# A change to a kernel

A Trainium2 kernel in Tile. Each change is traced through the code before it is run; then its result is given, and at the end why.

## The inputs

From the reference program:

~~~python
D_MODEL = 1024
BATCH = 1
SEQ = 512
DEPTH = 2
D_BRANCH = 512
M_HEADS = 4
M_HEAD_DIM = D_BRANCH // M_HEADS
M_CHUNK = 64
M_CONV = 4
R_BLOCKS = 8
R_BLOCK_DIM = D_BRANCH // R_BLOCKS
R_CONV = 4
R_C = 8.0
A_HEADS = 8
A_HEAD_DIM = D_BRANCH // A_HEADS
IDX_HEADS = 8
IDX_DIM = 64
TOPK_MAX = 256
Q_BLOCK = 128
ROPE_THETA = 10000.0
D_FF = 3 * D_MODEL
FFN_CONV = 3
EPS = 1e-6
IN_SPLITS = (
    2 * D_BRANCH,
    D_BRANCH,
    D_BRANCH,
    M_HEADS,
    M_HEADS,
    D_BRANCH,
    D_BRANCH,
    D_BRANCH,
    D_BRANCH,
    D_BRANCH,
    IDX_HEADS * IDX_DIM,
    IDX_DIM,
    IDX_HEADS,
    3 * D_MODEL,
)
N_IN = sum(IN_SPLITS)
CHUNK = 64
D_RWKV = D_MODEL // 2
HEAD_SIZE = 64
N_HEADS = D_RWKV // HEAD_SIZE
D_DECAY_LORA = max(32, int(round(1.8 * D_MODEL ** 0.5 / 32)) * 32)
D_AAA_LORA = max(32, int(round(1.8 * D_MODEL ** 0.5 / 32)) * 32)
D_MV_LORA = max(32, int(round(0.7 * D_MODEL ** 0.5 / 32)) * 32)
D_POOL = D_MODEL // 2
N_MOD = 6 * D_MODEL
def setup_inputs(seed=0):
    out = dict(first_inputs(seed))
    for name, value in second_inputs(seed + 1).items():
        if name != "x":
            out[name + "_2"] = value
    return out
def setup_inputs(seed=0):
    import zlib
    import numpy as np
    out = dict(_drawn_inputs(seed))
    spreads = {}
    factors = {'mlstm_conv_b': 5.5,
     'mlstm_i_bias': 64.0,
     'mlstm_norm': 5.305,
     'rglru_b_a': 44.713,
     'rglru_b_x': 23.775,
     'ffn_conv_b': 3.239,
     'norm_final': 2.729,
     'v_down_2': 2.987,
     'mu_v_2': 7.021,
     'w_up_2': 8.0,
     'a0_2': 8.0,
     'v0_2': 64.0,
     'v_up_2': 2.956,
     'k_k_2': 15.22,
     'k_a_2': 4.192,
     'lnx_g_2': 10.987,
     'lnx_b_2': 60.595,
     'pool_scale_2': 9.388,
     'norm_ffn': 4.118,
     'norm2_g_2': 3.491}
    for name, (base, spread) in spreads.items():
        noise = np.random.default_rng([zlib.crc32(name.encode()), seed]).standard_normal(out[name].shape)
        drawn = base * np.exp(spread * noise) if base else spread * noise
        out[name] = __import__('jax').numpy.asarray(drawn.astype(out[name].dtype))
    for name, factor in factors.items():
        out[name] = (out[name] * factor).astype(out[name].dtype)
    return out
~~~

## The kernel

This version passes the check below. Parts that the changes do not touch are left out, as marked.

~~~python
from contextlib import ExitStack, contextmanager
import ml_dtypes
import numpy as np
import concourse.bass as bass
import concourse.tile as tile
from concourse import mybir
from concourse._compat import with_exitstack
F32 = mybir.dt.float32
BF16 = mybir.dt.bfloat16
F32R = mybir.dt.float32r
I32 = mybir.dt.int32
ACTF = mybir.ActivationFunctionType
ALU = mybir.AluOpType
S = 512
DM = 1024
KD = 8
DEPTH = 2
MB = 4
NH_M = 4
DFF1 = 3072
DFF2 = 2816
UNIT = 1024
EPS_N = 1e-6
EPS_GN = 64e-5
NEG = -1e30
TOPK = 128
RWC = 64
PW = (2, 4, 8, 16)
EXP_HALF = 0.6065306597126334
OFF1 = {}
_o = 0
for _n, _w in (("qk", 1024), ("mv", 512), ("mo", 512), ("mi", 4), ("mf", 4), ("rx", 512), ("rg", 512),
               ("aq", 512), ("ak", 512), ("av", 512), ("qi", 512), ("ki", 64), ("w", 8), ("gates", 3072)):
    OFF1[_n] = (_o, _o + _w)
    _o += _w
def _fm(key, kt, mts):
    gm = UNIT // (kt * 128)
    return [(key, g, kt, min(gm, mts - g * gm) * 128) for g in range((mts + gm - 1) // gm)]
def weight_units():
    u = []
# ... lines 41 to 60 left out
UNITS = weight_units()
UIDX = {(k, g): i for i, (k, g, _, _) in enumerate(UNITS)}
VEC = {}
def _vec_plan():
    n = 0
    def add(key, w):
        nonlocal n
        VEC[key] = (n, n + w)
        n += w
# ... lines 70 to 80 left out
NVEC = _vec_plan()
SMALL = {}
def _small_plan():
    n = 0
    for l in range(DEPTH):
        for k, w in (("wa", 512), ("wx", 512), ("wa2", 512), ("g0", 512), ("gv", 512), ("pw", 512)):
            SMALL[(k, l)] = (n, n + w)
            n += w
    return n
NSMALL = _small_plan()
CST = {}
def _cst_plan(block, items):
    o = 0
    for n, w in items:
        CST[n] = (block, o, o + w)
        o += w
    return o
# ... lines 98 to 101 left out
def consts():
    cs = [np.zeros((128, n), np.float32) for n in (NC0, NC1, NC2, NC3)]
    def put(n, a):
        b, lo, hi = CST[n]
        cs[b][:, lo:hi] = a
    i = np.arange(128)
    eye = np.eye(128, dtype=np.float32)
# ... lines 109 to 129 left out
def pack(inp):
    inp = {k: np.asarray(v) for k, v in inp.items()}
    W = {}
    def fm(key, w):
        k, n = w.shape
        kt = k // 128
        if n % 128:
            w = np.concatenate([w, np.zeros((k, 128 - n % 128), w.dtype)], 1)
            n = w.shape[1]
        gm = UNIT // (kt * 128) * 128
        w = w.reshape(kt, 128, n).transpose(1, 0, 2)
        for g in range((n + gm - 1) // gm):
            W[key, g] = w[:, :, g * gm:(g + 1) * gm].reshape(128, -1)
    vec = np.zeros((128, NVEC), np.float32)
    def pv(key, a):
        lo, hi = VEC[key]
        vec[:, lo:hi] = np.ascontiguousarray(a).reshape(hi - lo, 128).T
    small = np.zeros((128, NSMALL), np.float32)
    def psm(key, a, r0=0):
        lo, hi = SMALL[key]
        small[r0:r0 + a.shape[0], lo:lo + a.shape[1]] = a
    for l in range(DEPTH):
        w = inp["w_in"][l]
        def c1(n):
            return w[:, OFF1[n][0]:OFF1[n][1]]
# ... lines 155 to 190 left out
        for nm, src in (("wa", "rglru_w_a"), ("wx", "rglru_w_x")):
            lo = SMALL[nm, l][0]
            for n in range(8):
                i, e = divmod(n, 2)
                small[64 * e:64 * e + 64, lo + i * 128 + 64 * e:lo + i * 128 + 64 * e + 64] = inp[src][l, n]
        w = inp["w_in_2"][l]
        s1 = w[:, 1536:1664]
# ... lines 198 to 244 left out
    wst = np.zeros((len(UNITS), 128, UNIT), np.float32)
    for i, (k, g, kt, n) in enumerate(UNITS):
        wst[i, :, :kt * n] = W[k, g]
    c0, c1, c2 = consts()
    return {
# ... lines 250 to 262 left out
def kernel_body(ctx: ExitStack, tc: tile.TileContext, aps: dict, out: bass.AP, taps=None, stop=None,
                           start=None):
    nc = tc.nc
    V, A, G, T = nc.vector, nc.scalar, nc.gpsimd, nc.tensor
    taps = taps or {}
    cp = ctx.enter_context(tc.tile_pool(name="cp", bufs=1))
    wp = ctx.enter_context(tc.tile_pool(name="wp", bufs=2))
    sp = ctx.enter_context(tc.tile_pool(name="sp", bufs=4))
    cur = {n: (ctx.enter_context(tc.tile_pool(name="u" + n, bufs=b)), "u") for n, b in (("h", 16), ("v", 4))}
    dp = ctx.enter_context(tc.tile_pool(name="dp", bufs=1, space=bass.MemoryType.DRAM))
    @contextmanager
    def phase(sb, ps):
        with ExitStack() as e:
            new = {k: (e.enter_context(tc.tile_pool(name="u" + k, bufs=n)), "u") for k, n in sb.items()}
            new.update({k: (e.enter_context(tc.tile_pool(name="p" + k, bufs=n, space=bass.MemoryType.PSUM)), "p")
                        for k, n in ps.items()})
            old = dict(cur)
            cur.update(new)
            yield
            cur.clear()
            cur.update(old)
    def first_of(*tags):
        return next(t for t in tags if t in cur)
    def U(name, tag, shape=(128, 512), dt=F32):
        return cur[tag][0].tile(list(shape), dt, name=name, tag="u" + tag)
    def SM(name, n, bufs=4):
        return sp.tile([128, n], F32, name=name, tag=name, bufs=bufs)
    def MX(name, tag="lin"):
        return cur[tag][0].tile([128, 512], F32, name=name, tag="p" + tag)
    def tap(name, tiles):
        if name in taps:
            o = taps[name]
            for i, t in enumerate(tiles):
                nc.scalar.dma_start(o[i], t.bitcast(F32) if t.dtype == F32R else t)
    def endstage(name):
        if stop == name:
            raise Stop()
    cst = {}
    def load_consts(b):
        if b == 0:
            cst[0] = cp.tile([128, NC0], F32, name="cst0")
            A.dma_start(cst[0], aps["c0"])
            return
        t = cp.tile([128, NC2 + NC3 // 2], F32, name=f"cst{b}", tag="cblk")
        n = NC1 if b == 1 else NC2 + NC3 // 2
        A.dma_start(t[:, :n], aps[f"c{b}"])
        cst[b] = t
        if b == 2:
            cst[3] = t[:, NC2:].bitcast(BF16)
    load_consts(0)
    vec = cp.tile([128, NVEC], F32, name="vec")
    A.dma_start(vec, aps["vec"])
    x = [cp.tile([128, S], F32, name=f"x{k}") for k in range(KD)]
    sums2 = cp.tile([128, 2 * S], F32, name="sums")
    sums = [sums2[:, i * S:i * S + S] for i in range(2)]
    for sl in (slice(0, S // 2), slice(S // 2, S)):
        for k in range(KD):
            nc.sync.dma_start(x[k][:, sl], aps["xT"][k * 128:(k + 1) * 128, sl])
    def C(n, lo=0, hi=None):
        k, a, b = CST[n]
        return cst[k][:, a + lo:(b if hi is None else a + hi)]
    def VC(k, l=0):
        a, b = VEC[k, l]
        return vec[:, a:b]
    ident = C("ident")
    def split(src, nm, tag, scale=1.0, ltag=None):
        H = U(nm + "H", tag, dt=F32R)
        L = U(nm + "L", ltag or tag, dt=F32R)
        if isinstance(scale, float) and scale == 1.0:
            A.copy(H, src)
            V.tensor_sub(L, src, H.bitcast(F32))
        else:
            A.activation(H, src, ACTF.Copy if isinstance(scale, float) else ACTF.Identity, bias=0.0, scale=scale)
            V.scalar_tensor_tensor(L, src, scale, H.bitcast(F32), op0=ALU.mult, op1=ALU.subtract)
        return H, L
    def wunit(key, g, tag=None, sub=None):
        sub = sub or V.tensor_tensor
        i = UIDX[key, g]
        _, _, kt, n = UNITS[i]
        w = kt * n
        raw = wp.tile([128, UNIT], F32, name="raw", tag="raw", bufs=3)
        if tag:
            hl = [[U("w" + p, tag, dt=F32R) for _ in range(2)] for p in "hl"]
        else:
            hl = [[wp.tile([128, UNIT // 2], F32R, name="w" + p, tag="w" + p, bufs=5) for _ in range(2)] for p in "hl"]
        cut = list(zip(*hl))
        q = w // len(cut)
        nc.sync.dma_start(raw[:, :w], aps["wst"][i, :, :w])
        with tc.high_priority(offset=300):
            for j, (h, l) in enumerate(cut):
                sl = slice(j * q, (j + 1) * q)
                A.copy(h[:, :q], raw[:, sl])
                sub(l[:, :q], raw[:, sl], h[:, :q].bitcast(F32), op=ALU.subtract)
        kc = kt // len(cut)
        def part(k, c):
            o = slice(k % kc * n + c.start, k % kc * n + c.stop)
            return [t[:, o] for t in cut[k // kc]]
        return part
    HALVES = (slice(0, S // 2), slice(S // 2, S))
    ALL = slice(0, S)
    later = []
    def run_later(n=None):
        if n and later:
            later[0][0] -= n
        while later and (n is None or later[0][0] <= 0):
            later.pop(0)[1]()
    soon = []
    def run_soon():
        while soon:
            soon.pop(0)()
    def lin_fm(*a, **k):
        for _ in lin_steps(*a, **k):
            pass
    def lin_steps(key, mts, hs, evac, first=0, last=0, tag="lin", fine=0):
        kt = len(hs)
        gm = UNIT // (kt * 128)
        units = {}
        spare = first_of("fm", "f", "e")
        def fetch(m, tag):
            if m // gm not in units:
                units[m // gm] = wunit(key, m // gm, tag, G.tensor_tensor if fine else None)
        def part(m, ps, sl, k):
            wh, wl = units[m // gm](k, slice((m % gm) * 128, (m % gm) * 128 + 128))
            for i, (w_, h_) in enumerate(((wh, hs[k][0]), (wh, hs[k][1]), (wl, hs[k][0]))):
                T.matmul(ps[:, sl], w_, h_[:, sl], start=(k == 0 and i == 0), stop=(k == kt - 1 and i == 2))
            run_later(2 if sl is ALL else 1)
        if first:
            ps = [MX("lnt", t) for t in {"at": ("at", "at", "lin", "lin"), "T2": ("T2",) * 3,
                                         "x": ("x", "x", "x", "lin")}[first_of("at", "T2", "x")][:first]]
            for m in range(first):
                fetch(m, spare if m > 1 else None)
            for sl in HALVES:
                for m0 in range(0, first, 2):
                    for k in range(kt):
                        for m in range(m0, min(m0 + 2, first)):
                            part(m, ps[m], sl, k)
                run_later()
            for m in range(first):
                evac(m, ps[m])
                yield True
        for m in range(first, mts - last):
            units = {g: u for g, u in units.items() if g >= m // gm}
            fetch(m, None)
            ps = MX("lnt", tag)
            for k in range(kt):
                part(m, ps, ALL, k)
                if k == 3:
                    run_soon()
                if fine and k % fine == fine - 1 and k < kt - 1:
                    yield False
            evac(m, ps)
            yield True
        for m in range(mts - last, mts):
            fetch(m, spare)
        for sl in HALVES if last else ():
            for m in range(mts - last, mts):
                ps = MX("lnt", tag)
                for k in range(kt):
                    part(m, ps, sl, k)
                evac(m, ps, sl)
                yield True
    def lin_tm(*a, **k):
        for _ in tm_steps(*a, **k):
            pass
    def tm_steps(key, hs, evac, first=0, fine=0):
        pts = []
        def ev(m, ps):
            t = U("vT", "v")
            A.copy(t, ps)
            pts.append(t)
        yield from lin_steps(key, 4, hs, ev, first=first, fine=fine)
        for t in range(4):
            pt = MX("vt")
            for m in range(4):
                T.transpose(pt[:, m * 128:m * 128 + 128], pts[m][:, t * 128:t * 128 + 128], ident)
            evac(t, pt)
            yield
    def rsqrt(v, n, nm):
        y = SM(nm + "y", n)
        t = SM(nm + "t", n)
        V.tensor_scalar(y.bitcast(I32), v.bitcast(I32), -0.5, float(0x5F3759DF), op0=ALU.mult, op1=ALU.add)
        for _ in range(3):
            V.tensor_mul(t, y, y)
            V.scalar_tensor_tensor(t, t, -0.5, v, op0=ALU.mult, op1=ALU.mult)
            V.scalar_tensor_tensor(y, t, 1.5, y, op0=ALU.add, op1=ALU.mult)
        return y
    def square(k, sl=ALL, g=None):
        for acc, sc in ((sums[0], 1.0),) + (((sums[1], g[:, k:k + 1]),) if g is not None else ()):
            if k == 0:
                A.activation(acc[:, sl], x[k][:, sl], ACTF.Square, scale=sc)
                continue
            sq = U("sq", "v")
            A.activation(sq[:, sl], x[k][:, sl], ACTF.Square, scale=sc)
            if k < 4 or sl is HALVES[1]:
                G.tensor_tensor(acc[:, sl], acc[:, sl], sq[:, sl], op=ALU.add)
            else:
                V.tensor_add(acc[:, sl], acc[:, sl], sq[:, sl])
    def bcast(r, dst, sl):
        dg = U("dg", "v", (128, 256))
        for t in range(2):
            V.tensor_scalar(dg[:, t * 128:(t + 1) * 128], ident, r[:, t:t + 1], None, op0=ALU.mult)
        R = MX("R", first_of("pb", "ch", "nm"))
        T.matmul(R[:, sl], C("ones"), dg, start=True, stop=True)
        A.copy(dst[:, sl], R[:, sl])
    def rms_finish(sl, twice=False):
        ms = MX("ms", first_of("pb", "ch", "nm"))
        for t in range(4 if twice else 2):
            o = sl.start + t % 2 * 128
            T.matmul(ms[:, t:t + 1], sums[t // 2][:, o:o + 128], C("ones", 0, 1), start=True, stop=True)
        n = 4 if twice else 2
        v = SM("rmsv", 4, 2)[:, :n]
# ... lines 474 to 485 left out
    def normed(g, shift=None):
        hs = [(U("hH", "h", dt=F32R), U("hL", "h", dt=F32R)) for _ in range(KD)]
        def half(sl):
            for k in range(KD):
                h = U("hn", "v", (128, 256))
                V.scalar_tensor_tensor(h, x[k][:, sl], g[:, k:k + 1], sums[0][:, sl], op0=ALU.mult, op1=ALU.mult)
                H, L = hs[k][0][:, sl], hs[k][1][:, sl]
# ... lines 493 to 498 left out
                else:
                    A.activation(H, h, ACTF.Identity, bias=shift[:, k:k + 1], scale=1.0)
                    V.scalar_tensor_tensor(L, h, shift[:, k:k + 1], H.bitcast(F32), op0=ALU.add, op1=ALU.subtract)
        ready.append(hs)
        return half
    ready = []
    D1, D2, D3, D4 = 5, 11, 14, 10
    def norm_halves(name, l):
# ... lines 507 to 509 left out
        def spread():
            next(st[0])
            half.append(final_norm(VC("fin")) if name == "final" else normed(*gain_shift(name, l)))
            half[0](HALVES[0])
        def spread2():
            next(st[1])
            half[0](HALVES[1])
        def one():
            later.extend([[D1, lambda: next(st[0])], [D2, spread]])
        def other():
            run_later()
            later.extend([[D3, lambda: next(st[1])], [D4, spread2]])
        return one, other
    def gain_shift(name, l):
        if name == "mix1":
            return VC("nmix", l),
        if name == "ffn1":
            return VC("nffn", l),
        if name == "ffn2":
            return gains[l][:, 8:16], mods[l][:, 24:32]
        if l:
            return gains[l][:, 0:8], mods[l][:, 0:8]
        gn = SM("gn", 8, 1)
        V.tensor_mul(gn, gains[l][:, 0:8], VC("nfin"))
        return gn, mods[l][:, 0:8]
    def taps_conv(ps, taps_w, bias, nt, tag="v"):
        y = U("cv", tag)
        A.activation(y, ps, ACTF.Identity, bias=bias, scale=taps_w[nt - 1])
        for d in range(1, nt):
            V.scalar_tensor_tensor(y[:, d:], ps[:, :S - d], taps_w[nt - 1 - d], y[:, d:], op0=ALU.mult, op1=ALU.add)
        return y
    def both(*gens):
        gens = [iter(g_) for g_ in gens]
        while gens:
            for g_ in list(gens):
                if next(g_, gens) is gens:
                    gens.remove(g_)
            yield
    def together(*gens):
        for _ in both(*gens):
            pass
    def lent(gen, n):
        for _ in range(n):
            if next(gen, gen) is gen:
                return
            yield
    def merge(*a):
        for _ in merge_steps(*a):
            pass
    def merge_steps(key_g, key_b, l, hs, ys, merged, tag, ytag, fine=0, done=None):
        yhl = [split(y, "y", ytag, sc) for y, sc in ys]
        gt = []
        def evg(m, ps):
            t = U("gt", tag)
            A.activation(t, ps, ACTF.Tanh, scale=0.5)
            gt.append(t)
        def evb(m, ps):
            if merged[m] is None:
                t = U("mg", tag)
                V.scalar_tensor_tensor(t, gt[m], 1.0, ps, op0=ALU.add, op1=ALU.mult)
                merged[m] = t
            else:
                t = U("mt", tag)
                i = V.scalar_tensor_tensor(t, gt[m], 1.0, ps, op0=ALU.add, op1=ALU.mult)
                G.tensor_tensor(merged[m], merged[m], t, op=ALU.add)
                if done and m:
                    with tc.issue_after(i.ins):
                        done(m - 1)
        sg, sb = lin_steps((key_g, l), 8, hs, evg, fine=fine), lin_steps((key_b, l), 8, yhl, evb, fine=fine)
        for _ in range(8):
            for st in sg, sb:
                while not next(st):
                    yield
                yield
    CS = {}
    def rope_tables():
# ... lines 586 to 599 left out
        MAGIC = 12582912.0
# ... lines 601 to 614 left out
    def rope(q, n, o, ps=None):
        sw = U("sw", "t")
        for i in range(0, n, 32):
            A.dma_start(sw[i:i + 32], q[i ^ 32:(i ^ 32) + 32])
        V.tensor_mul(o[:n], q[:n] if ps is None else ps, CS["c"][:n])
        G.tensor_tensor(sw[:n], sw[:n], CS["s"][:n], op=ALU.mult)
        G.tensor_tensor(o[:n], o[:n], sw[:n], op=ALU.add)
    def rope_ev(lst, nm, tag):
        def ev(m, ps):
            q = U("rq", "t")
            A.copy(q, ps)
            lst.append(U(nm, tag))
            rope(q, 128, lst[m], ps)
        return ev
    def dsa_mask(j, qi, kid, wcol, masks):
        wd = 128 * (j + 1)
        acc = U("sc", "sc")
        for h in range(8):
            e, p = h % 2, h // 2
            ps = MX("is", "pb")
            T.matmul(ps[:, :wd], qi[p][64 * e:64 * e + 64, j * 128:j * 128 + 128], kid[64 * e:64 * e + 64, :wd],
                     start=True, stop=True)
            rl = U("rl", "rl")
            A.activation(rl[:, :wd], ps[:, :wd], ACTF.Relu, scale=64 ** -0.5 * 8 ** -0.5)
            w_ = wcol[:, j, 4 + h:5 + h]
            if h == 0:
                V.tensor_scalar(acc[:, :wd], rl[:, :wd], w_, None, op0=ALU.mult)
            else:
                V.scalar_tensor_tensor(acc[:, :wd], rl[:, :wd], w_, acc[:, :wd], op0=ALU.mult, op1=ALU.add)
            yield
        V.tensor_add(acc[:, wd - 128:wd], acc[:, wd - 128:wd], C("dmask"))
# ... lines 646 to 652 left out
    def dsa_attend(j, q, k, v, mk, yc):
# ... lines 654 to 656 left out
        def softmax(h):
            p, r = h // 2, slice(64 * (h % 2), 64 * (h % 2) + 64)
            ps = MX("at", "at")
            T.matmul(ps[:, :wd], q[p][r, j * 128:j * 128 + 128], k[p][r, :wd], start=True, stop=True)
            lg = lgs[h] = U("lg", "t")
            mrow = SM("mrow", 1, 8)
# ... lines 663 to 671 left out
        def transposed(h):
            tp = MX("tp", "at")
            for i in range(j + 1):
                T.transpose(tp[:, i * 128:i * 128 + 128], lgs[h][:, i * 128:i * 128 + 128], ident)
            pts[h] = U("pt", "t")
            A.copy(pts[h][:, :wd], tp[:, :wd])
        def values(h):
            p, r = h // 2, slice(64 * (h % 2), 64 * (h % 2) + 64)
            for i in range(j + 1):
                T.matmul(pv[r, p * 128:p * 128 + 128], v[i][:, h * 64:h * 64 + 64], pts[h][:, i * 128:i * 128 + 128],
                         start=(i == 0), stop=(i == j))
# ... lines 683 to 694 left out
    def dsa(q, k, v, qi, kid, wcol, yc):
        masks = {0: C("dmask")}
        for j in range(4):
            yield from both(dsa_attend(j, q, k, v, masks[j], yc), dsa_mask(j + 1, qi, kid, wcol, masks) if j < 3 else ())
    def mlstm(smt, l, q, k, v, mo, ya):
# ... lines 700 to 727 left out
        for h in range(4):
            gb = MX("gb", "pb")
            T.matmul(gb, ident[r, 64 + h:65 + h].to_broadcast([4, 128]), Gt[r], start=True, stop=True)
            gs = U("gs", "t")
            A.copy(gs, gb)
# ... lines 733 to 735 left out
            P = []
            for i in range(4):
                D = U("D", "t")
# ... lines 739 to 741 left out
                sp_ = MX("sp", "pb")
                T.matmul(sp_[:, i * 128:], k[h][:, i * 128:i * 128 + 128], q[h][:, i * 128:], start=True, stop=True)
                V.scalar_tensor_tensor(D[:, i * 128:], sp_[:, i * 128:], 0.25 * 128 ** -0.5, D[:, i * 128:],
                                       op0=ALU.mult, op1=ALU.mult)
# ... lines 746 to 778 left out
    def rglru(l, xc, gl):
# ... lines 780 to 793 left out
        for nm in ("wa", "wx"):
            wax[nm] = U("sw" + nm, "t")
            lo = SMALL[nm, l][0]
            nc.sync.dma_start(wax[nm], aps["small"][:, lo:lo + 512])
        ns = tmp[:, 16:20]
        V.tensor_scalar(ns, spl, -2.0, None, op0=ALU.mult)
        tr, dec = [], []
        for i in range(4):
            tr.append(U("tr", "t"))
            ti = U("ti", "t")
            for nm, t, c in (("wa", tr[i], i), ("wx", ti, 4 + i)):
                ps = MX("rps")
                T.matmul(ps, wax[nm][:, i * 128:i * 128 + 128], xc[i], start=True, stop=True)
                A.activation(t, ps, ACTF.Tanh, bias=hb[:, c:c + 1], scale=0.5)
            dec.append(U("dec", "fm"))
# ... lines 809 to 822 left out
        def gates(c):
            def ev(m, ps):
                gs[c][m] = glu(c, m, ps)
            lin_fm((names[0] % c, l), chunks[c], hs, ev, first=4 if c == order[0] else 0)
# ... lines 827 to 829 left out
            def ev_u(m, ps):
                h, sc = gs[c][m](ps)
                hid.append(split(h, "f", "c", sc))
# ... lines 833 to 842 left out
    def add1(m, ps, sl=ALL):
        V.tensor_add(x[m][:, sl], x[m][:, sl], ps[:, sl])
    def finishing(mts, upd, name, l):
        one, other = norm_halves(name, l)
        def f(m, ps, sl=ALL):
            upd(m, ps, sl)
            square(m, sl, VC("nfin") if (name, l) == ("mix2", 0) else None)
            if m == mts - 1:
                (one if sl is HALVES[0] else other)()
        return f
    def mix1(l):
        hs = ready.pop()
        tap(f"h{l}", [h for h, _ in hs])
        v = []
        def ev_v(t, ps):
            vt = U("v", "fd")
            A.copy(vt, ps)
            v.append(vt)
# ... lines 861 to 880 left out
        def ev_qk(m, ps):
            y = taps_conv(ps, [cw[:, t * 8 + m:t * 8 + m + 1] for t in range(4)], cb[:, m:m + 1], 4)
            s = U("qk", "fm")
            A.activation(s, y, ACTF.Tanh, scale=0.5)
            V.scalar_tensor_tensor(s, s, 1.0, y, op0=ALU.add, op1=ALU.mult)
            qk.append(s)
        def ev_mv(t, ps):
            vt = U("mv", "fm", (128, 4, 129))
            A.copy(vt[:, :, :128], ps.rearrange("p (h d) -> p h d", h=4))
            G.memset(vt[:, :, 128:129], 1.0)
            mv.append(vt)
        def ev_mo(m, ps):
            t = U("mo", "fm")
            A.activation(t, ps, ACTF.Tanh, scale=0.5)
            mo.append(t)
        def beside():
            yield from lin_steps(("qk", l), 8, hs, ev_qk, fine=1)
            yield from tm_steps(("mv", l), hs, ev_mv, fine=1)
            yield from lin_steps(("mo", l), 4, hs, ev_mo, fine=1)
        together(dsa(q, k, v, qi, kid, wcol, yc), beside())
        del q, k, v, qi, kid
        tap(f"yc{l}", yc)
        rcw, rcb = VC("rcw", l), VC("rcb", l)
        ya, xc, gl = [], [], []
        def ev_rx(m, ps):
            xc.append(taps_conv(ps, [rcw[:, t * 4 + m:t * 4 + m + 1] for t in range(4)], rcb[:, m:m + 1], 4, "fd"))
        def ev_rg(m, ps):
            gl.append(U("rg", "fd"))
            A.copy(gl[m], ps)
        def beside():
            yield from lin_steps(("rx", l), 4, hs, ev_rx, fine=2)
            yield from lin_steps(("rg", l), 4, hs, ev_rg, fine=2)
        together(mlstm(smt, l, qk[:4], qk[4:], mv, mo, ya), beside())
        tap(f"ya{l}", ya)
        endstage(f"mix{l}")
        merged = [None] * 8
        mnh = SM("mnh", 4, 1)
        V.tensor_scalar(mnh, VC("mn", l), 0.5, None, op0=ALU.mult)
        together(rglru(l, xc, gl), merge_steps("g2", "br2", l, hs, [(y, 1.0) for y in yc], merged, "fd", "fd", 2))
        tap(f"yb{l}", gl)
        merge("g0", "br0", l, hs, [(y, mnh[:, i:i + 1]) for i, y in enumerate(ya)], merged, "fd", "fd")
        mhl = []
        def halve(m):
            mhl.append(split(merged[m], "m", "fd", 0.5))
# ... lines 925 to 929 left out
    def ffn1(l):
        hs = ready.pop()
        fcw, fcb = VC("fcw", l), VC("fcb", l)
        def glu(c, m, ps):
            j = 4 * c + m
            y = taps_conv(ps, [fcw[:, t * 24 + j:t * 24 + j + 1] for t in range(3)], fcb[:, j:j + 1], 3, "y")
            A.activation(y, y, ACTF.Gelu_apprx_tanh)
            def fin(ps_u):
                V.tensor_mul(y, y, ps_u)
                return y, 1.0
            return fin
# ... lines 941 to 943 left out
    def final_norm(g):
        def half(sl):
            for k in range(KD):
                V.scalar_tensor_tensor(x[k][:, sl], x[k][:, sl], g[:, k:k + 1], sums[0][:, sl], op0=ALU.mult,
                                       op1=ALU.mult)
                nc.sync.dma_start(out[k * 128:(k + 1) * 128, sl], x[k][:, sl])
        return half
    mods = [cp.tile([128, 48], F32, name=f"mod{l}") for l in range(DEPTH)]
    gains = [cp.tile([128, 16], F32, name=f"gain{l}") for l in range(DEPTH)]
    csilu = cp.tile([128, 8], F32, name="csilu")
# ... lines 954 to 979 left out
    def small(nm, l, tag):
        t = U("sm_" + nm, tag)
        lo = SMALL[nm, l][0]
        nc.sync.dma_start(t, aps["small"][:, lo:lo + 512])
        return t
    vfd = dp.tile([4, 128, 512], F32, name="vfd")
    def upd(md, o):
        def f(m, ps, sl=ALL):
            V.scalar_tensor_tensor(x[m][:, sl], ps[:, sl], md[:, o + m:o + m + 1], x[m][:, sl], op0=ALU.mult, op1=ALU.add)
        return f
    xd = dp.tile([8, 128, 512], F32, name="xd")
    def mix2(l):
        md = mods[l]
        hs = ready.pop()
        fused = l == 0
        vf, y = x[:4], x[4:]
# ... lines 996 to 998 left out
        def shift(y_, ps, c):
            A.activation(y_, ps, ACTF.Identity, bias=0.0, scale=om[:, c:c + 1])
            V.scalar_tensor_tensor(y_[:, 1:], ps[:, :S - 1], mu[:, c:c + 1], y_[:, 1:], op0=ALU.mult, op1=ALU.add)
        def shift_ev(lst, c0, nm, tag):
            def ev(m, ps):
                lst.append(U(nm, tag))
                shift(lst[m], ps, c0 + m)
            return ev
        ss, rr, kf = [], [], []
        lin_fm(("2s", l), 3, hs, shift_ev(ss, 12, "ss", "f"), first=3)
        A.activation(ss[0][0:64], ss[0][0:64], ACTF.Tanh)
        for i in (1, 2):
            n = 128 if i == 1 else 32
            A.activation(ss[i][:n], ss[i][:n], ACTF.Tanh, scale=0.5)
            V.tensor_scalar(ss[i][:n], ss[i][:n], 0.5, 0.5, op0=ALU.mult, op1=ALU.add)
        hb = SM("h2b", 12, 1)
        for i, n in enumerate(("w0", "a0", "v0")):
            V.tensor_scalar(hb[:, 4 * i:4 * i + 4], VC(n, l), 0.5, None, op0=ALU.mult)
        wsm = {}
        rows = {"wup": ("wa2", 0, 64), "aup": ("wa2", 64, 128), "gup0": ("g0", 0, 128), "gup1": ("gv", 0, 32),
                "vup": ("gv", 32, 64)}
        def lora(nm, src, i, ps=None, start=True, stop=True, tag="T2"):
            ps = ps or MX("lo", tag)
            n, lo, hi = rows[nm]
            T.matmul(ps, wsm[n][lo:hi, i * 128:i * 128 + 128], src[lo:hi], start=start, stop=stop)
            return ps
        for k in range(KD):
            if fused:
                V.scalar_tensor_tensor(x[k], x[k], VC("nfin")[:, k:k + 1], sums[1], op0=ALU.mult, op1=ALU.mult)
            nc.sync.dma_start(xd[k], x[k])
        rw = Rwkv(l, ss, rr, kf, vf, y, lora, hb)
        def preps(p):
            while len(kf) <= p:
                yield
            yield from rw.prep(p)
            while len(rr) <= p:
                yield
            rw.prep_r(p)
        def kr():
            wsm.update({n: small(n, l, "f") for n in ("wa2", "gv")})
            yield from lin_steps(("2k", l), 4, hs, shift_ev(kf, 4, "kf", "f"), fine=2)
            yield from lin_steps(("2r", l), 4, hs, shift_ev(rr, 0, "rr", "f"), fine=2)
        together(kr(), *[preps(p) for p in range(4)])
        def ev_vf(m, ps):
            shift(vf[m], ps, 8 + m)
            rw.bonus(m)
        pwt = small("pw", l, "f")
        yb = []
        def ev_p(g, ps):
            win = PW[g]
            z = U("z", "v")
            A.copy(z, ps)
            cs = U("cs", "v")
            V.tensor_tensor_scan(cs, C("ones")[:, 0:1].to_broadcast([128, S]), z, 0.0, op0=ALU.mult, op1=ALU.add)
            d = U("d", "v")
            V.tensor_mul(d[:, :win], cs[:, :win], C("invc", g * 16, g * 16 + win))
            V.tensor_sub(d[:, win:], cs[:, win:], cs[:, :S - win])
            V.tensor_sub(d[:, :win], d[:, :win], z[:, :win])
            V.scalar_tensor_tensor(d[:, win:], d[:, win:], 1.0 / win, z[:, win:], op0=ALU.mult, op1=ALU.subtract)
            def project():
                p2 = MX("p2")
                T.matmul(p2, pwt[:, g * 128:g * 128 + 128], d, start=True, stop=True)
                t = U("yb2", "f")
                A.copy(t, p2)
                yb.append(t)
            soon.append(project)
        merged = [None] * 8
        psc = VC("ps", l)
        gt1 = []
        def ev_g1(m, ps):
            gt1.append(U("gt1", "bk"))
            A.activation(gt1[m], ps, ACTF.Tanh, scale=0.5)
        def ev_b1(m, ps):
            merged[m] = U("mg", "f")
            V.scalar_tensor_tensor(merged[m], gt1[m], 1.0, ps, op0=ALU.add, op1=ALU.mult)
        def beside():
            yield from lin_steps(("2p", l), 4, hs, ev_p, fine=2)
            tap(f"2yb{l}", yb)
            yield from lin_steps(("2g1", l), 8, hs, ev_g1, fine=2)
        together(rw.invert(), lin_steps(("2v", l), 4, hs, ev_vf, fine=2))
        rw.begin()
        NQ = S // (2 * RWC)
        fill = beside()
        together(rw.ready(0), lent(fill, 3))
        for Q in range(NQ - 1):
            together(rw.chain(Q), rw.ready(Q + 1), lent(fill, 15))
        for _ in fill:
            pass
        run_soon()
        yb = [split(t, "y", "f", psc[:, i:i + 1]) for i, t in enumerate(yb)]
        together(rw.chain(NQ - 1), lin_steps(("2pr1", l), 8, yb, ev_b1, fine=2))
        gt0 = []
        def ev_g0(m, ps):
            gt0.append(U("gt0", "f"))
            A.activation(gt0[m], ps, ACTF.Tanh, scale=0.5)
        wsm["g0"] = small("g0", l, "f")
        def gate():
            for p in range(4):
                yield
                gp = lora("gup0", ss[1], p, stop=False, tag="ch")
                lora("gup1", ss[2], p, ps=gp, start=False)
                V.tensor_mul(y[p], y[p], gp)
                yhl.append(split(y[p], "y", "f"))
        yhl = []
        together(lin_steps(("2g0", l), 8, hs, ev_g0, fine=4), gate())
        tap(f"2ya{l}", y)
        endstage(f"2mix{l}")
        for k in range(KD):
            nc.sync.dma_start(x[k], xd[k])
        def ev_b0(m, ps):
            t = U("mt", "f")
            i = V.scalar_tensor_tensor(t, gt0[m], 1.0, ps, op0=ALU.add, op1=ALU.mult)
            G.tensor_tensor(merged[m], merged[m], t, op=ALU.add)
            if m:
                with tc.issue_after(i.ins):
                    halve(m - 1)
        mhl = []
        def halve(m):
            mhl.append(split(merged[m], "m", "bk", 0.5, "ar"))
        lin_fm(("2pr0", l), 8, yhl, ev_b0, tag="T2")
        halve(7)
        lin_fm(("2out", l), 8, mhl, finishing(8, upd(md, 16), "ffn2", l), last=4)
        tap(f"2xm{l}", x)
        endstage(f"2xm{l}")
    def ffn2(l):
        md = mods[l]
        hs = ready.pop()
        def glu(c, m, ps):
            y = U("sg", "y")
            A.activation(y, ps, ACTF.Silu)
            def fin(ps_u):
                V.tensor_mul(y, y, ps_u)
                return y, 1.0
            return fin
        ffn(l, hs, [4] * 5 + [2], ("2fg%d", "2fu%d", "2fd%d"), glu, upd(md, 40), ("mix2", l + 1) if l < DEPTH - 1 else ("final", 0))
        tap(f"2xf{l}", x)
    def c4(t):
        return t.rearrange("p (c t) -> p c t", c=4)
    def msk(n, hi=128):
        return C(n)[:hi].unsqueeze(1).to_broadcast([hi, 4, CST[n][2] - CST[n][1]])
    class Rwkv:
        NC = S // RWC
        def __init__(self, l, ss, rr, kf, vf, y, lora, hb):
            self.l, self.ss, self.rr, self.kf, self.vf, self.y, self.lora, self.hb = l, ss, rr, kf, vf, y, lora, hb
            self.AR, self.BK, self.W, self.k2 = [], [], [], []
            self.ka = SM("ka", 8, 2)
            V.tensor_scalar(self.ka[:, 0:4], VC("ka", l), 0.5, None, op0=ALU.mult)
            V.tensor_scalar(self.ka[:, 4:8], VC("ka", l), -0.5, 1.0, op0=ALU.mult, op1=ALU.add)
            self.wc = SM("wc", self.NC * 4, 2).rearrange("p (c q) -> p c q", c=self.NC)
            self.AH, self.BKT = {}, {}
            self.st = None
        def prep(self, p):
            l, ss, kf, lora, hb, NC = self.l, self.ss, self.kf, self.lora, self.hb, self.NC
            ps = lora("wup", ss[0], p)
            lw = U("lw", "f")
            A.activation(lw, ps, ACTF.Tanh, bias=hb[:, p:p + 1], scale=0.5)
            G.tensor_scalar(lw, lw, -0.5 * EXP_HALF, -0.5 * EXP_HALF, op0=ALU.mult, op1=ALU.add)
            Lc = U("Lc", "f")
            V.tensor_tensor_scan(Lc, C("cs"), lw, 0.0, op0=ALU.mult, op1=ALU.add)
            yield
            ps = lora("aup", ss[0], p)
            a = U("a", "f")
            A.activation(a, ps, ACTF.Tanh, bias=hb[:, 4 + p:5 + p], scale=0.5)
            kcol = VC("kk", l)[:, p:p + 1]
# ... lines 1163 to 1166 left out
            for t in range(4):
                T.matmul(n2[:, 2 * t:2 * t + 2], sq[:, t * 128:t * 128 + 128], C("hsel"), start=True, stop=True)
            nv = SM("knv", 8)
            V.tensor_scalar(nv, n2[:, 0:8], 1e-24, None, op0=ALU.max)
# ... lines 1171 to 1185 left out
            W = U("W", "f")
# ... lines 1187 to 1201 left out
                self.BK.append(bk)
                self.AR.append(ar)
            self.W.append(W)
            self.k2.append(k2)
        def prep_r(self, p):
            rr = self.rr[p]
            for q in range(2):
                hs_ = slice(q * 256, q * 256 + 256)
                V.tensor_mul(self.AR[2 * p + q][:, :, 1], c4(self.W[p][:, hs_]), c4(rr[:, hs_]))
            V.scalar_tensor_tensor(rr, rr, VC("rk", self.l)[:, p:p + 1], self.k2[p], op0=ALU.mult, op1=ALU.mult)
        def bonus(self, p):
            l, vf = self.l, self.vf
            bp = MX("bp", "ch")
            T.matmul(bp, C("bones"), self.rr[p], start=True, stop=True)
            if l:
                ps = self.lora("vup", self.ss[2], p, tag="ch")
                sv = U("sv", "v")
                A.activation(sv, ps, ACTF.Tanh, bias=self.hb[:, 8 + p:9 + p], scale=0.5)
                dv = U("dv", "v")
                nc.sync.dma_start(dv, vfd[p])
                V.tensor_sub(dv, dv, vf[p])
                V.scalar_tensor_tensor(sv, sv, 1.0, dv, op0=ALU.add, op1=ALU.mult)
                V.scalar_tensor_tensor(vf[p], sv, 0.5, vf[p], op0=ALU.mult, op1=ALU.add)
            else:
                nc.sync.dma_start(vfd[p], vf[p])
            V.tensor_mul(self.y[p], vf[p], bp)
            A.activation(self.y[p], self.y[p], ACTF.Identity, bias=VC("lb", l)[:, p:p + 1])
        def begin(self):
            self.sbd = [t.rearrange("p (q h v) -> p q h v", q=4, h=2) for t in sums]
            self.swd = U("swd", "f", (128, 4, 64))
            for t in self.sbd:
                G.memset(t.rearrange("p q h v -> p (q h v)"), 0.0)
        def invert(self):
            AR, BK, NC = self.AR, self.BK, self.NC
            room = U("room", "room", (128, 2 * S))
            src = self.inv = room.rearrange("q (t x) -> q t x", t=32)
            for c in range(NC):
                for h in range(2):
                    am = c4(MX("am", "T2"))
                    r = slice(64 * h, 64 * h + 64)
                    for p in range(4):
                        T.matmul(am[:, p], BK[2 * p + c // 4][r, c % 4].rearrange("p s t -> p (s t)"),
                                 AR[2 * p + c // 4][r, c % 4].rearrange("p s t -> p (s t)"), start=True, stop=True)
                    ah = self.AH[c, h] = U("ah", "f", (128, 4, 128))
                    V.tensor_mul(ah, am, msk("mA"))
                    for e in range(2):
                        A.activation(src[64 * h + 32 * e:64 * h + 32 * e + 32, :, 4 * c:4 * c + 4],
                                     ah[32 * e:32 * e + 32, :, 32 * e:32 * e + 32].rearrange("s p t -> s t p"),
                                     ACTF.Copy, scale=-1.0)
                if c % 2:
                    yield
            V.transpose(sums2, room)
            Tn = sums2.rearrange("q (t s) -> q t s", t=32)
            V.memset(sums2[:, ::33], 1.0)
            for j in range(1, 31):
                n = 31 - j
                m = U("tm", "f")[:, :n * j].rearrange("q (t s) -> q t s", t=n)
                V.tensor_tensor(m, Tn[:, j + 1:, j:j + 1].to_broadcast([128, n, j]),
                                Tn[:, j:j + 1, :j].to_broadcast([128, n, j]), op=ALU.mult)
                V.tensor_add(Tn[:, j + 1:, :j], Tn[:, j + 1:, :j], m)
                if j % 4 == 0:
                    yield
            V.transpose(room, sums2)
        def ready(self, Q):
            BK, wc = self.BK, self.wc
            tn = U("tn", "f", (128, 16, 32))
            X = U("X", "f", (128, 16, 32))
            px = MX("px", "T2").rearrange("p (q c) -> p q c", q=16)
            up, lo = slice(0, 32), slice(32, 64)
            four = [(2 * e + h, self.AH[2 * Q + e, h]) for e in range(2) for h in range(2)]
            for n, (i, ah) in enumerate(four):
                c, h = 2 * Q + n // 2, n % 2
                for e in range(2):
                    cp_ = (A.copy, V.tensor_copy, G.tensor_copy)[(2 * n + e) % 3]
                    cp_(ah[32 * e:32 * e + 32, :, 32 * e:32 * e + 32].rearrange("s p t -> s t p"),
                        self.inv[64 * h + 32 * e:64 * h + 32 * e + 32, :, 4 * c:4 * c + 4])
            yield
            for i, ah in four:
                V.transpose(tn[up, 4 * i:4 * i + 4], ah[up, :, up])
            yield
            for i, ah in four:
                for p in range(4):
                    T.matmul(px[lo, 4 * i + p], ah[up, p, lo], tn[up, 4 * i + p], start=True, stop=True)
            A.copy(X[lo], px[lo])
            yield
            for e in range(2):
                c = 2 * Q + e
                bt = c4(MX("bt", "T2"))
                b2 = U("b2", "f", (128, 4, 128))
                for p in range(4):
                    A.activation(b2[:, p], BK[2 * p + c // 4][:, c % 4].rearrange("p s t -> p (s t)"), ACTF.Copy,
                                 scale=wc[:, c, p:p + 1])
                    T.transpose(bt[:, p], b2[:, p], ident)
                bkt = U("bkt", "f", (128, 4, 128))
                A.copy(bkt, bt)
                for p in range(4):
                    self.BKT[p, c] = bkt[:, p]
                yield
            p2 = MX("p2", "T2").rearrange("p (q c) -> p q c", q=16)
            for i, ah in four:
                for p in range(4):
                    T.matmul(p2[up, 4 * i + p], X[lo, 4 * i + p], ah[lo, p, lo], start=True, stop=True)
            for i, ah in four:
                A.activation(ah[up, :, lo], p2[up, 4 * i:4 * i + 4], ACTF.Copy, scale=-1.0)
            yield
        def chain(self, Q):
            AR, AH, BKT, wc, vf, y = self.AR, self.AH, self.BKT, self.wc, self.vf, self.y
            sbd, swd, NC = self.sbd, self.swd, self.NC
            for e in range(2):
                c = 2 * Q + e
                st = self.st
                q, cc = c // 4, c % 4
                if e == 0:
                    vt = MX("vt", "ch")
                    for p in range(4):
                        T.transpose(vt[:, p * 128:p * 128 + 128], vf[p][:, c * 64:c * 64 + 128], ident)
                    vts = U("vts", "f")
                    A.copy(vts, vt)
                    yps = MX("yp", "ch")
                    yield
                uv = U("uv", "f", (128, 4, 2, 64))
                A.copy(uv[64:128], vts[64 * e:64 * e + 64].rearrange("p (q h d) -> p q h d", q=4, h=2))
                yield
                R = MX("R", "ch")
                for p in range(4):
                    if st is not None:
                        T.matmul(R[0:64, p * 128:p * 128 + 128], AR[2 * p + q][:, cc, 0],
                                 st[:, p].rearrange("p h v -> p (h v)"), start=True, stop=False)
                    for h in range(2):
                        o = (2 * p + h) * 64
                        T.matmul(R[0:64, o:o + 64], AH[c, h][64:128, p, 0:64], uv[64:128, p, h], start=(st is None),
                                 stop=(st is None or h == 1))
                Rs = U("Rs", "f", (128, 4, 2, 64))
                Rv = R[0:64].rearrange("p (q h v) -> p q h v", q=4, h=2)
                A.activation(Rs[0:64, 0:2], Rv[:, 0:2], ACTF.Copy, scale=-1.0)
                V.tensor_scalar(Rs[0:64, 2:4], Rv[:, 2:4], -1.0, None, op0=ALU.mult)
                yield
                up_ = MX("up", "ch")
                for p in range(4):
                    for h in range(2):
                        o = (2 * p + h) * 64
                        T.matmul(up_[0:64, o:o + 64], AH[c, h][0:64, p, 0:64], Rs[0:64, p, h], start=True, stop=True)
                upv = up_[0:64].rearrange("p (q h v) -> p q h v", q=4, h=2)
                A.copy(uv[0:64, 0:2], upv[:, 0:2])
                V.tensor_copy(uv[0:64, 2:4], upv[:, 2:4])
                yield
                old = st
                if c < NC - 1:
                    sn = MX("sn", "ch")
                    for p in range(4):
                        for h in range(2):
                            T.matmul(sn[64 * h:64 * h + 64, p * 64:p * 64 + 64], BKT[p, c][:, 64 * h:64 * h + 64],
                                     uv[:, p, h], start=True, stop=True)
                    snv = sn[:, :256].rearrange("p (q v) -> p q v", q=4)
                    new = sbd[c % 2]
                    for h in range(2):
                        r = slice(64 * h, 64 * h + 64)
                        if old is None:
                            V.tensor_copy(new[r, :, h], snv[r])
                        else:
                            V.tensor_add(new[r, :, h], snv[r], swd[r])
                    st = self.st = new
                yield
                for p in range(4):
                    if old is not None:
                        T.matmul(yps[64 * e:64 * e + 64, p * 128:p * 128 + 128], AR[2 * p + q][:, cc, 1],
                                 old[:, p].rearrange("p h v -> p (h v)"), start=True, stop=False)
                    for h in range(2):
                        o = yps[64 * e:64 * e + 64, (2 * p + h) * 64:(2 * p + h) * 64 + 64]
# ... lines 1371 to 1400 left out
    try:
        ps_f = dict(lin=4, nm=1, x=3)
        load_consts(1)
        with phase(dict(rope=2), {}):
            for l in range(DEPTH):
                with phase(dict(fd=20, sc=3, rl=2, t=8, fm=16), dict(lin=3, pv=1, pb=2, at=2)):
                    if l == 0:
                        halves = norm_halves("mix1", 0)
# ... lines 1409 to 1414 left out
                    mix1(l)
                with phase(dict(c=20, ada=4, y=8, e=16), ps_f):
                    ffn1(l)
        load_consts(2)
        tap("mods", mods)
        for l in range(DEPTH):
            with phase(dict(bk=8, ar=8, room=1, f=33), dict(lin=2, ch=3, T2=3)):
                mix2(l)
            with phase(dict(c=20, y=8, e=16), ps_f):
                ffn2(l)
                if l == DEPTH - 1:
# ... lines 1426 to 1428 left out
def kernel(**inputs):
# ... lines 1430 to 1434 left out
    for name, a in pack(inputs).items():
        arrays[f"in_{name}_dram"] = a
        aps[name] = nc.dram_tensor(f"in_{name}_dram", a.shape, mybir.dt.from_np(a.dtype), kind="ExternalInput").ap()
    out = nc.dram_tensor("out_0_dram", (DM, S), F32, kind="ExternalOutput").ap()
    with _tile.TileContext(nc) as tc:
        kernel_body(tc, aps, out)
    r = _run(nc, [arrays], core_ids=[0])
    return np.ascontiguousarray(r.results[0]["out_0_dram"].T)[None]
~~~

## The check

Each version is built for the chip and then run in the instruction-level simulator with its race detector on. The run must end, and the outputs must be finite and agree with the reference within bounds. A version can fail by a data race, a semaphore race, a deadlock, NaN or inf, wrong values, a read of memory that it has not written, or a refusal by the build. The simulator fills memory that was never written with NaN and refuses most reads of bytes that still belong to an earlier tile. Tile gives a tile its slot at its first write; tiles of one tag take their slots in the order in which the code first writes them, while other ready work may be reordered; a deadlock over slots is found when the kernel is built. The race detector takes semaphore waits and drains, with what follows from them, as order. Queue order serves between TensorE's matmuls and transposes, except in the row-tile case below; on another engine it does not order a compute instruction's write after an earlier compute instruction's read, whatever the distance. It also counts as data races, when nothing orders them, two engines on one PSUM bank and 32-partition quadrant, reads included; two matmuls from different row tiles of one tiling mode into one bank and quadrant; and two Pool instructions in which different Q7 cores both read or both write the same 16 partitions, the cores being counted from each operand's start partition. A wait on an engine's compute instruction covers its earlier compute instructions. Most reads of SBUF or PSUM bytes last written under another tensor's name are refused, padding included.

## Change 1, to the kernel above

~~~diff
--- before.py
+++ after.py
@@ -366,6 +366,9 @@
             later[0][0] -= n
         while later and (n is None or later[0][0] <= 0):
             later.pop(0)[1]()
+    newest = []
+    def behind():
+        return tc.issue_after(newest[0])
     soon = []
     def run_soon():
         while soon:
@@ -384,7 +387,8 @@
         def part(m, ps, sl, k):
             wh, wl = units[m // gm](k, slice((m % gm) * 128, (m % gm) * 128 + 128))
             for i, (w_, h_) in enumerate(((wh, hs[k][0]), (wh, hs[k][1]), (wl, hs[k][0]))):
-                T.matmul(ps[:, sl], w_, h_[:, sl], start=(k == 0 and i == 0), stop=(k == kt - 1 and i == 2))
+                mm = T.matmul(ps[:, sl], w_, h_[:, sl], start=(k == 0 and i == 0), stop=(k == kt - 1 and i == 2))
+            newest[:] = [mm.ins]
             run_later(2 if sl is ALL else 1)
         if first:
             ps = [MX("lnt", t) for t in {"at": ("at", "at", "lin", "lin"), "T2": ("T2",) * 3,
@@ -1079,7 +1083,9 @@
         rw.begin()
         NQ = S // (2 * RWC)
         fill = beside()
-        together(rw.ready(0), lent(fill, 3))
+        for _ in range(4):
+            next(fill)
+        together(rw.ready(0), lent(fill, 6))
         for Q in range(NQ - 1):
             together(rw.chain(Q), rw.ready(Q + 1), lent(fill, 15))
         for _ in fill:
@@ -1279,9 +1285,10 @@
             for i, ah in four:
                 V.transpose(tn[up, 4 * i:4 * i + 4], ah[up, :, up])
             yield
-            for i, ah in four:
-                for p in range(4):
-                    T.matmul(px[lo, 4 * i + p], ah[up, p, lo], tn[up, 4 * i + p], start=True, stop=True)
+            with behind() if Q == 0 else ExitStack():
+                for i, ah in four:
+                    for p in range(4):
+                        T.matmul(px[lo, 4 * i + p], ah[up, p, lo], tn[up, 4 * i + p], start=True, stop=True)
             A.copy(X[lo], px[lo])
             yield
             for e in range(2):
~~~

### Trace

1. Hunks in order.
 - `newest = []` and `behind()`: a Python list, and a call to `tc.issue_after(newest[0])`.
 - `part`: keeps the third matmul's handle and stores `mm.ins`. Operands and start/stop flags are unchanged.
 - `mix2`: four bare `next(fill)` calls before `rw.ready(0)`, then `lent(fill, 6)` in place of 3. This moves the tiles of tags `lin`, `v`, `f`, `bk` and of the weight pool `wp` earlier relative to `ready` and `chain`.
 - `Rwkv.ready`: the sixteen `px` matmuls (tag `T2`) are traced under `behind()` when `Q == 0`, else under an empty `ExitStack()`.

2. Names. `behind` and `newest` are locals of the enclosing kernel function, and `Rwkv.ready` already closes over `T`, `V` and `MX` the same way. `ExitStack` is imported. The `with` line parses as one conditional expression. Is `newest[0]` set by then? The four `next(fill)` calls alone run `part` eight times, so the list holds one element. `.ins` is the attribute already taken from `V.scalar_tensor_tensor` for `issue_after`. The anchor and the block's matmuls are both on TensorE, so the edges apply.

3. Counting `fill`. For `2p`, `kt = 8` and `fine = 2`: `False` after k = 1, 3, 5, then `True` after evacuation, so 4 steps per m. `2p` takes steps 1–16 and `2g1` steps 17–48. The bare calls finish m = 0, with `ev_p(0)` appending `project`. `ready(0)` then has rounds paired with steps 5–10. Round 1: ready's copies, step 5. Round 2: the `tn` transposes, then step 6, which does k = 2 and 3 of m = 1 and runs `project` 0. Round 3: the `px` matmuls, with the anchor being m = 1, k = 3.

4. Can the anchor wait on `px`? It needs `hs`, the weight unit of m = 1, and a `lin` slot. There are 2 `lin` slots: the tile of m = 1 follows the last `2v` tiles and m = 0, all with readers traced earlier (`shift`, `A.copy(z, ps)`). The `wh`/`wl` slots are released by earlier matmuls. Nothing there reads `px`, `X` or any later product. The edge runs from an earlier instruction to later ones, and no slot wait leads back.

5. Does the edge weaken data order? `px` reads `ah[up]`, written in `invert` and not among the blocks rewritten for `lo`, and `tn[up]`, written by VectorE. Those dependencies are still traced; an additional NoSync edge to an unrelated matmul replaces none of them. `px` lies in a `T2` bank and the anchor in a `lin` bank, and two live tiles never share a bank. The 32-row matmuls of `px` therefore do not meet the anchor, a full-row matmul, in one bank.

6. Slots of `f`, 33. Live at `ready(0)`: `ah` 8 × 2 = 16, `ss[1]` and `ss[2]`, `gv`, `pwt`: 20, leaving 13. The others printed (`wa2`, `ss[0]`, `rr`, `kf`, `lw`, `Lc`, `a`, `W`, `tm`) have had their last readers traced. Ordered first writes: `tn`, `yb2[0]`, `X`, b2, bkt, b2, bkt, `yb2[1]` (step 10). `tn` and `b2` end with readers that need no later `f` tile; `X` ends with the `p2` matmuls, which come in tag `T2` after the second `bt` and so need the second `b2`. Does `yb2[0]` before `X` close a loop? It needs `project`, hence `d`, `pwt` and a `lin` slot freed by `A.copy(z, ps)`; none needs `X`.

7. First trip Q = 0 takes steps 11–25. `yb2[2]` comes at step 14 (round 4), `yb2[3]` at step 18 (round 8). Near round 5: two old bkt, three yb2, vts, uv, X, two new bkt and b2: 11 of 13. `X` is released by the `p2` matmuls, which need `ah`, a `T2` bank and, by the order of tag `T2`, the second `bt` with its `b2`. At e = 1: one old bkt, two new, four yb2, swd, uv, Rs give 10, while the two `ah` of c = 0 have come free. Part of `chain` is left out, so its temporaries cannot be counted; before the change `yb2[3]` also arrived within Q = 0 (round 15), so the end of that trip holds the same four.

8. Tag `bk`, 8 slots, all held by `BK`. `gt1[m]` is evacuated at step 16 + 4(m+1): 20, 24, 28, 32, 36, 40, 44, 48. `gt1[0]` falls in Q = 0 round 10. `ready(1)` has six yields and reads `BK[2p + 0]` for the last time in rounds 4 and 5, so four slots come free for `gt1[0..3]`.

9. Middle trip Q = 1 takes steps 26–40. `gt1[4]` (36) and `gt1[5]` (40) are traced before `ready(3)`, which reads `BK[2p + 1]` in Q = 2. Can those evacuations hold up `ready(3)`? They hold both `lin` slots and stall later `2g1` tiles and their weights. `ready(3)` takes `T2` and `f` tiles, reads `self.inv`, `AH`, `BK` and `wc`, and takes no `lin` or `bk` tile. All `yb2` have been written by step 18, so no `f` tile waits on `lin`. Other ready work may pass the waiting activation, so `ready(3)` finishes, the four slots fall free and `gt1[4..7]` follow. Steps 36 and 40 came in Q = 2 rounds 3 and 7 before the change, the first also ahead of `ready(3)`'s reads. Whether the unseen tail of `chain` takes `lin` is not shown, and no claim rests on it.

10. Last trip Q = 2: steps 41–48, and on exhaustion `lent` returns through `next(gen, gen)`. `for _ in fill` is then empty. `run_soon()` finds an empty list, since `project` 3 ran at step 18. `yb` has 4 entries in order before `split`. The total work is unchanged.

11. Memory read early by the moved steps: `pwt`, `hs`, `C("ones")` and `C("invc")` are all written before `rw.begin()`. The `v` tag (4 slots) gets z, cs, d after `bonus`, which is already traced, and d is released by `project`. `begin` clears `sums` after `invert`'s `V.transpose(room, sums2)`; the moved steps do not touch `sums`. The Pool subtractions of weights touch other tiles than ready's Pool copies.

12. Layer 1 repeats this with `newest` overwritten by its own `part` calls, so no stale anchor from another phase remains. For Q > 0 the empty `ExitStack` adds no edge.

13. Weighing. No arithmetic operand or accumulation flag changes. The riskiest new access is the earlier `gt1[4]` and `gt1[5]` write into `bk`; `ready`'s use of only `T2` and `f` (`bt = c4(MX("bt", "T2"))`) lets the release happen. The new edge points backward in trace order only. The remaining doubt is the unseen tail of `chain` with slots of `lin` and `f`. A pass is forecast.

Verdict before the run: it passes the check (chance of passing: 85 in 100).

### Result

The version passed the check.

## Why change 1 passed

A near version deadlocked:

~~~text
DeadlockException: Deadlock detected!
Tile gt1_20362 (needed by I-20363, InstActivation from kernel.py::1074) is waiting for a slot of tag 'ubk' of pool 'ubk' (bufs=8); all of that tag's slots are held by bk_18709, bk_18809, bk_18909, bk_18980, gt1_19965, gt1_20060, gt1_20155, gt1_20275.
Tile raw_21039 (needed by I-21044, InstDMACopy from kernel.py::350) is waiting for a slot of tag 'raw' (without tag= or offset=, a tile's tag is its name) of pool 'wp' (bufs=3); all of that tag's slots are held by raw_20782, raw_20862, raw_20943.
[cut]
~~~

From that version to this one:

~~~diff
--- before.py
+++ after.py
@@ -1286,5 +1286,5 @@
                 V.transpose(tn[up, 4 * i:4 * i + 4], ah[up, :, up])
             yield
-            with behind():
+            with behind() if Q == 0 else ExitStack():
                 for i, ah in four:
                     for p in range(4):
~~~

The easiest break is at `Q == 2`. `fill` has then made 40 steps, so `gt1[0..3]` and the four `BK[2p + 1]` tiles fill the 8 `bk` slots. `gt1[4]` and `gt1[5]` are due but wait, and their `ps` tiles keep both `lin` slots. Only `ready(3)`, through its `b2` activations, makes the last reads of those `BK` tiles.

In the near version `with behind():` also covers `ready(3)`. Its `px` matmuls come after step 42, so their anchor is the 2g1 matmul of m = 6, k = 3. That matmul needs a `lin` slot, which needs the evacuation of m = 4, which needs a `bk` slot. The `bk` slot needs `b2`, which comes after `X` in tag `f`, and `X` copies `px`. The cycle closes.

The message fits: a `gt1` tile waits for `ubk`, held by four `bk_` and four `gt1_` tiles. The `raw` wait is likely the weight queue backing up behind it.

`with behind() if Q == 0 else ExitStack()` leaves only the edge of `ready(0)`, whose anchor (2p, m = 1, k = 3) evacuates into tag `v` and needs no `bk` slot. The deciding rule: a tile waits while all slots of its tag are held, and that wait is a deadlock if an `issue_after` edge puts the reads that would free a slot behind a matmul that itself needs the waiting evacuation.

On a chip. No chip run of this version is shown, and a pass in the simulator leaves that open.

The trace in hindsight. The forecast was right. Step 9 decided it, together with step 12: `ready(3)` "takes no `lin` or `bk` tile", and for Q > 0 no edge is added, so the slots fall free. Step 5 is false in "not among the blocks rewritten": `px` reads `ah[up, p, lo]`, and `A.activation(ah[up, :, lo], p2...)` overwrites that block later, after `p2`, which needs `X` from `px`. Step 13's "backward in trace order only" is true but closes nothing: the near version's edges point backward too, and it deadlocked. Step 4's tracing of the anchor's slots is what closes it. Step 7 rests on left-out lines of `chain`; the pass shows that the slots of `f` and `lin` suffice for the build, but does not confirm its counts.

To carry over. When `tc.issue_after` ties matmuls to the newest matmul of an interleaved stream, trace for each trip which slots the anchor's output tile and the evacuations before it wait for, and whether the tied block's own successors free them.
